# Spatial-gating value projection moved to the channel-major path, with PE transposes into the token-major buffer

A Trainium2 kernel in raw Bass, reviewed for correctness before it was run.

## The reference

~~~python
import jax, jax.numpy as jnp
from jax import lax
import numpy as np
D_MODEL = 1024
BATCH = 1
SEQ = 1024
DEPTH = 2
CHUNK = 64
BRANCH_WIDTH = D_MODEL // 2
N_BRANCHES = 4
HEAD_DIM = 64
N_Q_HEADS = BRANCH_WIDTH // HEAD_DIM
N_KV_HEADS = 2
Q_PER_KV = N_Q_HEADS // N_KV_HEADS
KV_WIDTH = N_KV_HEADS * HEAD_DIM
WINDOW = 128
WINDOW_CHUNKS = WINDOW // CHUNK
ROPE_THETA = 10000.0
POOL_WINDOWS = (2, 4, 8, 16)
N_POOL_GROUPS = len(POOL_WINDOWS)
POOL_GROUP = BRANCH_WIDTH // N_POOL_GROUPS
SGU_CHUNK = 128
N_SGU_GROUPS = 4
SGU_GROUP = BRANCH_WIDTH // N_SGU_GROUPS
CONV_WIDTH = 31
EPS = 1e-6
_SIZES = (
    BRANCH_WIDTH, KV_WIDTH, KV_WIDTH, BRANCH_WIDTH,
    BRANCH_WIDTH, BRANCH_WIDTH,
    BRANCH_WIDTH, BRANCH_WIDTH, BRANCH_WIDTH,
    BRANCH_WIDTH, BRANCH_WIDTH, BRANCH_WIDTH,
    N_BRANCHES * D_MODEL,
)
IN_WIDTH = int(sum(_SIZES))
SPLIT_POINTS = tuple(int(v) for v in np.cumsum(_SIZES)[:-1])
kernel_name = "hybrid_parallel_gated_streaming_block"
def rms_norm(x, g):
    xf = x.astype(jnp.float32)
    y = xf * lax.rsqrt(jnp.mean(xf * xf, axis=-1, keepdims=True) + EPS)
    return (y * g.astype(jnp.float32)).astype(x.dtype)
def layer_norm(x, g, b):
    xf = x.astype(jnp.float32)
    mu = jnp.mean(xf, axis=-1, keepdims=True)
    xc = xf - mu
    y = xc * lax.rsqrt(jnp.mean(xc * xc, axis=-1, keepdims=True) + EPS)
    return (y * g.astype(jnp.float32) + b.astype(jnp.float32)).astype(x.dtype)
def rope_tables(seq):
    pos = jnp.arange(seq, dtype=jnp.float32)
    inv = 1.0 / (ROPE_THETA ** (jnp.arange(0, HEAD_DIM, 2, dtype=jnp.float32) / HEAD_DIM))
    ang = pos[:, None] * inv[None, :]
    return jnp.cos(ang), jnp.sin(ang)
def apply_rope(x, cos, sin):
    xf = x.astype(jnp.float32)
    x1, x2 = jnp.split(xf, 2, axis=-1)
    c = cos[None, :, None, :]
    s = sin[None, :, None, :]
    return jnp.concatenate([x1 * c - x2 * s, x2 * c + x1 * s], axis=-1).astype(x.dtype)
def window_attention(q, k, v, sinks):
    B, S = q.shape[0], q.shape[1]
    nc = S // CHUNK
    qb = q.reshape(B, nc, CHUNK, N_KV_HEADS, Q_PER_KV, HEAD_DIM)
    pad = ((0, 0), ((WINDOW_CHUNKS - 1) * CHUNK, 0), (0, 0), (0, 0))
    kp = jnp.pad(k, pad).reshape(B, nc + WINDOW_CHUNKS - 1, CHUNK, N_KV_HEADS, HEAD_DIM)
    vp = jnp.pad(v, pad).reshape(B, nc + WINDOW_CHUNKS - 1, CHUNK, N_KV_HEADS, HEAD_DIM)
    kb = jnp.concatenate([kp[:, i:i + nc] for i in range(WINDOW_CHUNKS)], axis=2)
    vb = jnp.concatenate([vp[:, i:i + nc] for i in range(WINDOW_CHUNKS)], axis=2)
    scale = HEAD_DIM ** -0.5
    s = jnp.einsum('bcqhgd,bckhd->bchgqk', qb, kb,
                   preferred_element_type=jnp.float32) * scale
    key_chunk = (jnp.arange(nc)[:, None] - (WINDOW_CHUNKS - 1)
                 + (jnp.arange(WINDOW) // CHUNK)[None, :])
    valid = key_chunk >= 0
    s = jnp.where(valid[None, :, None, None, None, :], s, -jnp.inf)
    sink = sinks.astype(jnp.float32).reshape(N_KV_HEADS, Q_PER_KV)[None, None, :, :, None, None]
    m = jnp.maximum(jnp.max(s, axis=-1, keepdims=True), sink)
    p = jnp.exp(s - m)
    p = p / (jnp.sum(p, axis=-1, keepdims=True) + jnp.exp(sink - m))
    o = jnp.einsum('bchgqk,bckhd->bcqhgd', p.astype(vb.dtype), vb)
    return o.reshape(B, S, N_Q_HEADS * HEAD_DIM)
def multiscale_pool(p, w_mix, scale):
    B, S, C = p.shape
    pf = p.astype(jnp.float32)
    cs = jnp.cumsum(pf, axis=1)
    t = jnp.arange(1, S + 1, dtype=jnp.float32)
    outs = []
    for gi, w in enumerate(POOL_WINDOWS):
        lo, hi = gi * POOL_GROUP, (gi + 1) * POOL_GROUP
        c = cs[..., lo:hi]
        lag = jnp.pad(c, ((0, 0), (w, 0), (0, 0)))[:, :S]
        mean = (c - lag) / jnp.minimum(t, float(w))[None, :, None]
        outs.append(mean - pf[..., lo:hi])
    pooled = jnp.stack(outs, axis=2).astype(p.dtype)
    mixed = jnp.einsum('bsgc,gcd->bsgd', pooled, w_mix).reshape(B, S, C)
    return mixed * scale
def spatial_gating(u, v, ln_g, ln_b, w_s, b_s):
    B, S, C = u.shape
    v = layer_norm(v, ln_g, ln_b)
    n = S // SGU_CHUNK
    vb = v.reshape(B, n, SGU_CHUNK, N_SGU_GROUPS, SGU_GROUP)
    blk = jnp.arange(SGU_CHUNK) // CHUNK
    mask = blk[None, :] <= blk[:, None]
    w = jnp.where(mask[None], w_s, jnp.zeros_like(w_s))
    mixed = jnp.einsum('gij,bnjgc->bnigc', w, vb) + b_s.T[None, None, :, :, None]
    return u * mixed.reshape(B, S, C)
def conformer_conv(a, b, conv_w, conv_b, ln_g, ln_b):
    h = a * jax.nn.sigmoid(b)
    C = h.shape[-1]
    h = lax.conv_general_dilated(h, conv_w[:, None, :].astype(h.dtype), window_strides=(1,),
                                 padding=[(CONV_WIDTH - 1, 0)],
                                 dimension_numbers=('NWC', 'WIO', 'NWC'),
                                 feature_group_count=C) + conv_b
    h = layer_norm(h, ln_g, ln_b)
    return jax.nn.silu(h)
def hybrid_layer(x, cos, sin, norm_g, w_in, q_norm_g, k_norm_g, attn_sinks, pool_mix, pool_scale,
                 sgu_ln_g, sgu_ln_b, sgu_w, sgu_b, conv_w, conv_b, conv_ln_g, conv_ln_b,
                 w_branch, w_out):
    B, S, D = x.shape
    h = rms_norm(x, norm_g)
    proj = h @ w_in
    (q, k, v, z_a, p_in, z_b, u, v_sgu, z_c, glu_a, glu_b, z_d,
     merge) = jnp.split(proj, SPLIT_POINTS, axis=-1)
    q = apply_rope(rms_norm(q.reshape(B, S, N_Q_HEADS, HEAD_DIM), q_norm_g), cos, sin)
    k = apply_rope(rms_norm(k.reshape(B, S, N_KV_HEADS, HEAD_DIM), k_norm_g), cos, sin)
    v = v.reshape(B, S, N_KV_HEADS, HEAD_DIM)
    o_a = window_attention(q, k, v, attn_sinks)
    o_b = multiscale_pool(p_in, pool_mix, pool_scale)
    o_c = spatial_gating(u, v_sgu, sgu_ln_g, sgu_ln_b, sgu_w, sgu_b)
    o_d = conformer_conv(glu_a, glu_b, conv_w, conv_b, conv_ln_g, conv_ln_b)
    branches = jnp.stack([o_a * jax.nn.silu(z_a), o_b * jax.nn.silu(z_b),
                          o_c * jax.nn.silu(z_c), o_d * jax.nn.silu(z_d)], axis=2)
    branch_out = jnp.einsum('bsnw,nwd->bsnd', branches, w_branch)
    gates = jax.nn.sigmoid(merge.reshape(B, S, N_BRANCHES, D))
    mixed = jnp.sum(gates * branch_out, axis=2)
    return x + mixed @ w_out
def setup_inputs(seed: int = 0) -> dict:
    key = jax.random.key(seed)
    ks = jax.random.split(key, 20)
    f32 = jnp.float32
    nrm = lambda k, shape, s: jax.random.normal(k, shape, f32) * s
    L, W = DEPTH, BRANCH_WIDTH
    return {
        "x": nrm(ks[0], (BATCH, SEQ, D_MODEL), 1.0),
        "norm_g": 1.0 + nrm(ks[1], (L, D_MODEL), 0.05),
        "w_in": nrm(ks[2], (L, D_MODEL, IN_WIDTH), D_MODEL ** -0.5),
        "q_norm_g": 1.0 + nrm(ks[3], (L, HEAD_DIM), 0.05),
        "k_norm_g": 1.0 + nrm(ks[4], (L, HEAD_DIM), 0.05),
        "attn_sinks": nrm(ks[5], (L, N_Q_HEADS), 0.5),
        "pool_mix": nrm(ks[6], (L, N_POOL_GROUPS, POOL_GROUP, POOL_GROUP), POOL_GROUP ** -0.5),
        "pool_scale": 1.0 + nrm(ks[7], (L, W), 0.1),
        "sgu_ln_g": 1.0 + nrm(ks[8], (L, W), 0.05),
        "sgu_ln_b": nrm(ks[9], (L, W), 0.02),
        "sgu_w": nrm(ks[10], (L, N_SGU_GROUPS, SGU_CHUNK, SGU_CHUNK), SGU_CHUNK ** -0.5),
        "sgu_b": 1.0 + nrm(ks[11], (L, N_SGU_GROUPS, SGU_CHUNK), 0.1),
        "conv_w": nrm(ks[12], (L, CONV_WIDTH, W), CONV_WIDTH ** -0.5),
        "conv_b": nrm(ks[13], (L, W), 0.02),
        "conv_ln_g": 1.0 + nrm(ks[14], (L, W), 0.05),
        "conv_ln_b": nrm(ks[15], (L, W), 0.02),
        "w_branch": nrm(ks[16], (L, N_BRANCHES, W, D_MODEL), W ** -0.5),
        "w_out": nrm(ks[17], (L, D_MODEL, D_MODEL), D_MODEL ** -0.5),
    }
def reference(x, norm_g, w_in, q_norm_g, k_norm_g, attn_sinks, pool_mix, pool_scale,
              sgu_ln_g, sgu_ln_b, sgu_w, sgu_b, conv_w, conv_b, conv_ln_g, conv_ln_b,
              w_branch, w_out):
    cos, sin = rope_tables(x.shape[1])
    h = x
    for l in range(DEPTH):
        h = hybrid_layer(h, cos, sin, norm_g[l], w_in[l], q_norm_g[l], k_norm_g[l], attn_sinks[l],
                         pool_mix[l], pool_scale[l], sgu_ln_g[l], sgu_ln_b[l], sgu_w[l], sgu_b[l],
                         conv_w[l], conv_b[l], conv_ln_g[l], conv_ln_b[l], w_branch[l], w_out[l])
    return h
_drawn_inputs = setup_inputs
def setup_inputs(seed=0):
    import zlib
    import numpy as np
    out = dict(_drawn_inputs(seed))
    spreads = {}
    factors = {'q_norm_g': 8.0,
     'k_norm_g': 8.0,
     'attn_sinks': 8.0,
     'sgu_ln_g': 3.358,
     'sgu_ln_b': 7.84,
     'conv_b': 5.627,
     'conv_ln_g': 3.896,
     'conv_ln_b': 8.0}
    for name, (base, spread) in spreads.items():
        noise = np.random.default_rng([zlib.crc32(name.encode()), seed]).standard_normal(out[name].shape)
        drawn = base * np.exp(spread * noise) if base else spread * noise
        out[name] = __import__('jax').numpy.asarray(drawn.astype(out[name].dtype))
    for name, factor in factors.items():
        out[name] = (out[name] * factor).astype(out[name].dtype)
    return out
~~~

## The kernel before

This version passed the check below.

Parts that the change does not touch are left out, as marked.

~~~python
from contextlib import ExitStack
import concourse.bass as bass
from concourse import mybir
from concourse.alu_op_type import AluOpType as ALU
F32 = mybir.dt.float32
F32R = mybir.dt.float32r
ACT = mybir.ActivationFunctionType
AX = mybir.AxisListType
ds = bass.ds
P = 128
LAYERS = 2
D = 1024
SEQ = 1024
W = 512
HD = 64
CHUNK = 64
NCHUNK = SEQ // CHUNK
KT = D // P
WT = W // P
TT = SEQ // P
HALF = 512
NQT = 4
NPAIRS = TT * 2
TAPS = 31
PADC = TAPS + 1
POOL_W = (2, 4, 8, 16)
POOL_PAD = 16
H_TILES = [(), (0, 1), (2, 3), (4, 5), (6, 7), (), (), ()]
EPS = 1e-6
SCALE = HD ** -0.5
NEG = -1e30
S_GLU, S_VS, S_U, S_QKV, S_ZC, S_MC, S_ZA, S_MA, S_P, S_ZB, S_MB, S_ZD, S_MD, S_OUT, STEPS = (
    0, 8, 12, 16, 22, 26, 42, 46, 62, 66, 70, 86, 90, 106, 122)
PAIR = STEPS // 2
# ... lines 35 to 41 left out
UB = unit_bases()
UNITS = UB[STEPS]
UK = 4
UW = UK * P
SLOTS = 4
RAWS = 2
WARMUP = 16
HTMP = 4
C_G = 0
C_CW = C_G + KT
C_CB = C_CW + WT * TAPS
C_CLG = C_CB + WT
C_CLB = C_CLG + WT
C_PS = C_CLB + WT
C_SINK = C_PS + WT
C_N = C_SINK + 8
MAXS, NMAX, SDIFF, PSUM_, ESINK, DEN, RDEN = range(7)
R_G, R_B, R_BS, R_QK, R_N = 0, W, 2 * W, 3 * W, 3 * W + 2 * HD
def hybrid_block(nc, x, wstream, cols, rows, sgu_wt, pool_mix, rope, ident_in, mask_in, edge_in, out):
    ctx = ExitStack()
    with ctx:
        cursor = [(nc.sbuf_base + 63) // 64 * 64]
        def place(name, shape, dt, at=None):
            n = 4
            for v in shape[1:]:
# ... lines 67 to 72 left out
        def sem(name):
            return ctx.enter_context(nc.semaphore(name))
# ... lines 75 to 115 left out
        EV = [ev[:, p, POOL_PAD:POOL_PAD + SEQ] for p in range(2)]
# ... lines 117 to 135 left out
        acc = ctx.enter_context(nc.psum_tensor("acc", [P, 2, SEQ], F32))
        aux = ctx.enter_context(nc.psum_tensor("aux", [P, 2, SEQ], F32))
# ... lines 138 to 145 left out
        hi_split = sem("hi_split")
        unit_split = sem("unit_split")
        unit_used = sem("unit_used")
        acc_read = [sem(f"acc_read{p}") for p in range(2)]
        consts_made = sem("consts_made")
        par_ready = sem("par_ready")
        tok_summed = sem("tok_summed")
        rms_root = sem("rms_root")
        rms_diag = sem("rms_diag")
        rms_spread = sem("rms_spread")
        h_scaled = sem("h_scaled")
        h_hi = sem("h_hi")
        h_ready = sem("h_ready")
        v_made = sem("v_made")
        v_read = sem("v_read")
        turned = sem("turned")
        turn_read = sem("turn_read")
        sgu_var = sem("sgu_var")
        sgu_root = sem("sgu_root")
        vs_ready = sem("vs_ready")
        sgu_mixed = sem("sgu_mixed")
        sgu_read = sem("sgu_read")
        z_taken = sem("z_taken")
        gated = sem("gated")
        qk_meansq = sem("qk_meansq")
        qk_root = sem("qk_root")
        roped = sem("roped")
# ... lines 173 to 203 left out
        block = ctx.enter_context(nc.Block())
        def used(L, s, k=0):
            return L * UNITS + (UB[s] + k)
        def settle(eng):
            eng.sem_inc(settled, 1)
        def wait_read(eng, L, s, more=0):
            eng.wait_ge(acc_read[s % 2], L * PAIR + more + (s // 2 + 2))
        @block.sync
        def _(sp):
# ... lines 213 to 221 left out
            with sp.Fori(1, LAYERS * UNITS // RAWS) as b:
                for i in range(RAWS):
                    sp.wait_ge(unit_split, b * RAWS + (i - RAWS + 1))
                    sp.dma_start(raw[:, i, :], wstream[b * RAWS + i]).then_inc(raw_loaded[i], 16)
        @block.gpsimd
        def _(pool):
            def split(i, loads, n, first):
                pool.wait_ge(raw_loaded[i % RAWS], loads * 16)
                if not first:
                    pool.wait_ge(unit_used, n - (SLOTS - 1))
                    settle(pool)
                nc.gpsimd.tensor_scalar(whi[:, i, :], raw[:, i % RAWS, :], 1.0, 0.0, ALU.mult,
                                        ALU.add).then_inc(hi_split, 1)
                pool.wait_ge(hi_split, n + 1)
                nc.gpsimd.tensor_tensor(wlo[:, i, :], raw[:, i % RAWS, :],
                                        whi[:, i, :].bitcast(F32), ALU.subtract).then_inc(unit_split, 1)
            for i in range(SLOTS):
                split(i, i // RAWS + 1, i, True)
# ... lines 240 to 243 left out
        def _(pe):
            def unit(L, u, slot, kbase, p, src, first, last, halves=(0, 1), done=1):
                hi, lo = src
                pe.wait_ge(unit_split, L * UNITS + u + 1)
                for k in range(UK):
                    wh = whi[:, slot, k * P:(k + 1) * P]
# ... lines 250 to 257 left out
                if done:
                    mm.then_inc(unit_used, done)
            H = (hhi, hlo)
            B = (bhi, blo)
            def project(L, s, between=None, su=0, sr=0, halves=(0, 1), mixed=None):
                p = s % 2
                pe.wait_ge(acc_read[p], L * PAIR + sr + (s // 2 + 1))
                if mixed is not None:
                    pe.wait_ge(mix_ready, L * 2 * KT + (mixed * KT + UK))
# ... lines 267 to 271 left out
                unit(L, UB[s] + 1 + su, (UB[s] + 1) % SLOTS, UK, p, H, False, True, halves)
            def projects(L, s0, n, halves=(0, 1), mixed=None):
                with pe.Fori(0, n // 2) as it:
                    for i in range(2):
                        project(L, s0 + i, None, it * 4, it, halves, mixed)
            def first_tiles(L):
                for n in range(4):
                    p, k = n // 2, n % 2
                    if k == 0:
                        pe.wait_ge(acc_read[p], L * PAIR + 1)
                    pe.wait_ge(h_ready, L * 2 * KT + (k + 1) * UK)
                    unit(L, n, n, k * UK, p, H, k == 0, k == 1, (0,), 0)
# ... lines 284 to 289 left out
            def token_sums(stage, t):
                pe.wait_ge(xsq_added, stage * KT + KT)
                for n in range(TT // 2):
                    mm = nc.tensor.matmul(aux[:, 0, n:n + 1], sumsq[:, t * HALF + n * P:t * HALF + (n + 1) * P],
                                          ones[:, 0:1], start=True, stop=True)
                mm.then_inc(tok_summed, 1)
            def spread(stage, t):
                pe.wait_ge(rms_diag, stage + 1)
                nc.tensor.matmul(aux[:, 1, t * HALF:(t + 1) * HALF], ones[:],
                                 diag[:].rearrange("p n c -> p (n c)"),
                                 start=True, stop=True).then_inc(rms_spread, 1)
            def merge(L, s0, nb, attention=None):
                with pe.Fori(0, 2) as it:
                    for i in range(4):
                        s = s0 + 2 * i
                        if attention:
                            attention(0, it, i)
                        project(L, s, None, it * 12, it * 4)
                        if attention:
                            attention(1, it, i)
                        pe.wait_ge(gated, L * 16 + 4 * nb)
                        pe.wait_ge(acc_read[1], L * PAIR + it * 4 + (s // 2 + 1))
                        unit(L, UB[s + 1] + it * 12, UB[s + 1] % SLOTS, 0, 1, B, True, True)
                        if attention:
                            attention(2, it, i)
            def turn(L, n, prev):
                p = n % 2
                prev()
                for t in range(TT):
                    mm = nc.tensor.transpose(aux[:, p, t * P:(t + 1) * P],
                                             EV[p][:, t * P:(t + 1) * P], ident[:])
                mm.then_inc(turned, 1)
            def token_major_v(L):
                for k in range(KT):
                    slot = (UB[S_VS] + k) % SLOTS
                    pe.wait_ge(unit_split, L * UNITS + UB[S_VS] + k + 1)
                    for t in (range(4, 12) if k == 0 else range(TT)):
                        t = t % TT
                        if k == 0 and t in (0, 2):
                            pe.wait_ge(acc_read[t // 2], L * PAIR + (S_VS // 2 + 1))
                        banks = acc if t < 4 else aux
                        dst = banks[:, t % 4 // 2, t % 2 * HALF:(t % 2 + 1) * HALF]
                        for n, (m, w) in enumerate(((hhi, whi), (hlo, whi), (hhi, wlo))):
                            mm = nc.tensor.matmul(dst, m[:, k, t * P:(t + 1) * P], w[:, slot, :],
                                                  start=k == 0 and n == 0, stop=k == KT - 1 and n == 2)
                        if k == KT - 1 and t in (1, 3, 5):
                            mm.then_inc(v_made, 1)
                    mm.then_inc(unit_used, 1)
            def turn_qkv(L, j):
                def prev():
                    wait_read(pe, L, S_QKV + j)
                    if j >= 2:
                        pe.wait_ge(rot_read, L * 5 + (j - 1))
                    else:
                        pe.wait_ge(sgu_read, L * 4 + 4)
                turn(L, j, prev)
            def turn_rot(L, j):
                pe.wait_ge(roped, L * 5 + (j + 1))
                for t in range(TT):
                    mm = nc.tensor.transpose(aux[:, j % 2, t * P:(t + 1) * P],
                                             rot[:, j % 2, t * P:(t + 1) * P], ident[:])
                mm.then_inc(rot_turned, 1)
            def attention(L):
                def stage(which, it, i):
                    n0 = L * KT + it * 4 + i
                    if which == 0:
                        pe.wait_ge(staged, L * (KT + 1) + it * 4 + (i + 1))
                        if i == 0:
                            pe.wait_ge(rot_read, L * 5 + 5)
                            pe.wait_ge(turn_read, L * 6 + 6)
                        for n in range(4):
                            e, jp = n // 2, n % 2
                            for g in range(2):
                                mm = nc.tensor.matmul(
                                    aux[:, 0, g * HALF + n * P:g * HALF + (n + 1) * P],
                                    qs[g * HD:(g + 1) * HD, e, 2 * jp:2 * jp + 2, :],
                                    ks[g * HD:(g + 1) * HD, e, :], start=True, stop=True)
                        mm.then_inc(scored, 1)
                    elif which == 1:
                        pe.wait_ge(normed, n0 + 1)
                        pe.wait_ge(o_ready, n0 + 1)
                        for n in range(8):
                            mm = nc.tensor.transpose(aux[:, 1, n * P:(n + 1) * P], prob[:, n, :], ident[:])
                        mm.then_inc(p_turned, 1)
                    else:
                        pe.wait_ge(pt_ready, n0 + 1)
                        for e in range(2):
                            for g in range(2):
                                n = 4 * g + 2 * e
                                mm = nc.tensor.matmul(
                                    aux[g * HD:(g + 1) * HD, 1, e * 4 * CHUNK:(e + 1) * 4 * CHUNK],
                                    vst[:, (i % 2) * 2 + e, g * HD:(g + 1) * HD],
                                    probt[:, n:n + 2, :], start=True, stop=True)
                        mm.then_inc(pv_done, 1)
                return stage
            def ones_sum(src, p, done):
                for t in range(2):
                    mm = nc.tensor.matmul(aux[:, p, t * HALF:(t + 1) * HALF], ones[:],
                                          src[:, t * HALF:(t + 1) * HALF], start=True, stop=True)
                mm.then_inc(done, 1)
            def pool_mix_tile(L, j):
                pe.wait_ge(pooled_ready, L * WT + (j + 1))
                if j >= 2:
                    pe.wait_ge(ob_ready, L * WT + (j - 1))
                for t in range(2):
                    mm = nc.tensor.matmul(aux[:, j % 2, t * HALF:(t + 1) * HALF], pmix[:, j, :],
                                          pooled[:, j % 2, t * HALF:(t + 1) * HALF],
                                          start=True, stop=True)
                mm.then_inc(pool_mixed, 1)
            def sgu_mix(L, groups):
                if groups[0] == 0:
                    pe.wait_ge(vs_ready, L + 1)
                    pe.wait_ge(v_read, L * 2 + 2)
                for g in groups:
                    if g >= 2:
                        pe.wait_ge(sgu_read, L * 4 + (g - 1))
                    for n in range(TT):
                        mm = nc.tensor.matmul(aux[:, g % 2, n * P:(n + 1) * P],
                                              vs[:, n, g * P:(g + 1) * P], sgt[:, g, :],
                                              start=True, stop=True)
                    mm.then_inc(sgu_mixed, 1)
            pe.wait_ge(consts_made, 1)
            pe.wait_ge(xsq_added, 2)
            for _ in range(WARMUP):
                nc.tensor.matmul(acc[:, 1, 0:P], ones[:], ones[:], start=True, stop=True)
            token_sums(0, 0)
            spread(0, 0)
            for k in range(KT):
                pe.wait_ge(xsq_ready, KT + k + 1)
                nc.tensor.matmul(aux[:, 1, HALF:SEQ], ones[:], EV[k % 2][:, 0:HALF],
                                 start=k == 0, stop=k == KT - 1).then_inc(x_summed, 1)
            pe.wait_ge(const_loaded, 48)
            with pe.Fori(0, LAYERS) as L:
                first_tiles(L)
                projects(L, S_GLU + 2, 6)
                token_major_v(L)
                for j in range(4):
                    project(L, S_U + j)
                for j in range(6):
                    project(L, S_QKV + j, (lambda j=j: turn_qkv(L, j - 1)) if j else
                            (lambda: sgu_mix(L, (0, 1))))
                    if j == 0:
                        sgu_mix(L, (2, 3))
                    if j >= 2:
                        turn_rot(L, j - 2)
                for j in range(4):
                    project(L, S_ZC + j, (lambda: turn_qkv(L, 5)) if j == 0 else None)
                    if j == 0:
                        turn_rot(L, 4)
                merge(L, S_MC, 1, attention(L))
# ... lines 440 to 470 left out
        def _(act):
            def evac(L, s, dst, func, su=0):
                act.wait_ge(unit_used, L * UNITS + UB[s + 1] + su)
                nc.scalar.activation(dst, acc[:, s % 2, :], func).then_inc(acc_read[s % 2], 1)
            def take_z(L, zi, s0, i, it=0):
                act.wait_ge(z_taken, L * 12 + it * 2 + (zi * 4 + i + 1))
                evac(L, s0 + i, EV[(s0 + i) % 2], ACT.Silu, it * 4)
            def gates(L, s0, n_taken, d0=0, d1=KT):
                if n_taken:
                    act.wait_ge(z_taken, L * 12 + n_taken + 2)
                with act.Fori(d0, d1) as d:
                    act.wait_ge(acc_read[1], L * PAIR + d + (s0 // 2 + 1))
                    act.wait_ge(unit_used, L * UNITS + d * 3 + (UB[s0] + 2))
                    nc.scalar.activation(EV[0], acc[:, 0, :], ACT.Sigmoid).then_inc(acc_read[0], 1)
            def rms_stage(stage):
                act.wait_ge(tok_summed, stage + 1)
                nc.scalar.activation(rms[:], aux[:, 0, 0:TT // 2], ACT.Sqrt, bias=epst[:],
                                     scale=1.0 / D).then_inc(rms_root, 1)
            def h_rounded(stage, t, k, it=0):
                act.wait_ge(h_scaled, stage * KT + it + (k + 1))
                settle(act)
                nc.scalar.activation(hhi[:, ds(it + k, 1), t * HALF:(t + 1) * HALF], htmp[:, k % HTMP, :],
                                     ACT.Copy).then_inc(h_hi, 1)
            act.sem_inc(acc_read[0], 1)
            act.sem_inc(acc_read[1], 1)
# ... lines 496 to 524 left out
            with act.Fori(0, LAYERS) as L:
                nc.scalar.activation(par[:], allp[:].rearrange("p l n -> p (l n)")[:, ds(L * C_N, C_N)],
                                     ACT.Copy).then_inc(par_ready, 1)
                rms_stage(L * 2 + 1)
                with act.Fori(0, KT // HTMP) as it:
                    for i in range(HTMP):
                        h_rounded(L * 2 + 1, 1, i, it * HTMP)
                act.dma_start(rowb[:], rows[ds(L, 1), :].partition_broadcast(P)).then_inc(rows_loaded, 16)
                act.dma_start(sgt[:], sgu_wt[ds(L, 1)]).then_inc(rows_loaded, 16)
                act.wait_ge(h_ready, L * 2 * KT + 2 * KT)
                act.dma_start(cosb[:], rope[0]).then_inc(rope_loaded, 16)
                act.dma_start(sinb[:], rope[1]).then_inc(rope_loaded, 16)
                with act.Fori(0, WT) as j:
                    act.wait_ge(acc_read[1], L * PAIR + j + 1)
                    act.wait_ge(unit_used, L * UNITS + j * 4 + 2)
                    nc.scalar.activation(EV[0], acc[:, 0, :], ACT.Sigmoid).then_inc(acc_read[0], 1)
                act.wait_ge(acc_read[1], L * PAIR + (S_VS // 2 + 1))
                for p in range(2):
                    act.wait_ge(v_made, L * 3 + (p + 1))
                    nc.scalar.activation(vs[:, 2 * p:2 * p + 2, :].rearrange("p t c -> p (t c)"),
                                         acc[:, p, :], ACT.Copy).then_inc(acc_read[p], 2)
                for j in range(4):
                    evac(L, S_U + j, oc[:, j, :], ACT.Copy)
                    if j == 2:
                        act.wait_ge(sgu_var, L + 1)
                        nc.scalar.activation(st[:, 0, :], mv[:, :, 1], ACT.Sqrt,
                                             bias=epst[:]).then_inc(sgu_root, 1)
                def take_turned(j):
                    act.wait_ge(turned, L * 6 + (j + 1))
                    if j == 5:
                        nc.scalar.activation(vt[:], aux[:, 1, :], ACT.Copy).then_inc(turn_read, 1)
                        return
                    if j:
                        act.wait_ge(roped, L * 5 + j)
                    nc.scalar.activation(tok[:], aux[:, j % 2, :], ACT.Copy)
                    nc.scalar.activation(sqt[:], aux[:, j % 2, :], ACT.Square).then_inc(turn_read, 1)
                    act.wait_ge(qk_meansq, L * 5 + (j + 1))
                    nc.scalar.activation(stq[:, 1, :], stq[:, 0, :], ACT.Sqrt, bias=epst[:],
                                         scale=1.0 / HD).then_inc(qk_root, 1)
                def take_rotated(j):
                    act.wait_ge(rot_turned, L * 5 + (j + 1))
                    dst = kt[:] if j == NQT else qo[:, j, :]
                    nc.scalar.activation(dst, aux[:, j % 2, :], ACT.Copy).then_inc(rot_read, 1)
                for j in range(7):
                    if j:
                        take_turned(j - 1)
                    if j < 6:
                        if j >= 2:
                            act.wait_ge(turned, L * 6 + (j - 1))
                        evac(L, S_QKV + j, EV[j % 2], ACT.Copy)
                    else:
                        take_z(L, 0, S_ZC, 0)
                    if j >= 2:
                        take_rotated(j - 2)
                def stage_qk(m, prev):
                    for e in range(2):
                        nc.scalar.activation(qs[:, e, :, :],
                                             qo[:, :, ds(m * P + e * CHUNK, CHUNK)], ACT.Copy)
                    nc.scalar.activation(ks[:, 0, 0:CHUNK], kt[:, ds(m * P, CHUNK)], ACT.Copy)
                    nc.scalar.activation(ks[:, 0, CHUNK:P], kt[:, ds(prev * CHUNK, CHUNK)], ACT.Copy)
                    nc.scalar.activation(ks[:, 1, :], kt[:, ds(m * P, P)], ACT.Copy).then_inc(staged, 1)
                for j in range(1, 4):
                    if j == 3:
                        act.wait_ge(rot_read, L * 5 + 5)
                        stage_qk(0, NCHUNK - 1)
                    take_z(L, 0, S_ZC, j)
                act.wait_ge(z_taken, L * 12 + (4 + 2))
                act.wait_ge(turn_read, L * 6 + 6)
                with act.Fori(0, 2) as it:
                    for i in range(4):
                        s = S_MC + 2 * i
                        pt = it * (-4) + 7 if i == 0 else it * 4 + (i - 1)
                        v0 = (i % 2) * 2
                        nc.scalar.activation(vst[0:CHUNK, v0, :], vt[0:CHUNK, ds(it * 4 + i, 1), :], ACT.Copy)
                        nc.scalar.activation(vst[CHUNK:P, v0, :], vt[CHUNK:P, ds(pt, 1), :], ACT.Copy)
                        nc.scalar.activation(vst[:, v0 + 1, :], vt[:, ds(it * 4 + i, 1), :], ACT.Copy)
                        act.wait_ge(rowmax, L * KT + it * 4 + (i + 1))
                        for n in range(8):
                            nc.scalar.activation(
                                prob[:, n, :], aux[:, 0, n * P:(n + 1) * P], ACT.Exp,
                                bias=st[:, NMAX, n:n + 1], scale=SCALE, accum_out=st[:, PSUM_, n:n + 1])
                        nc.scalar.activation(st[:, ESINK, :], st[:, SDIFF, :], ACT.Exp).then_inc(probs_ready, 1)
                        if i < 3:
                            stage_qk(it * 4 + (i + 1), it * 8 + (2 * i + 1))
                        else:
                            stage_qk(it * (-4) + 4, 7)
                        act.wait_ge(acc_read[1], L * PAIR + it * 4 + (s // 2 + 1))
                        act.wait_ge(unit_used, L * UNITS + it * 12 + (UB[s] + 2))
                        nc.scalar.activation(EV[0], acc[:, 0, :], ACT.Sigmoid).then_inc(acc_read[0], 1)
                wait_read(act, L, S_ZA - 1)
                with act.Fori(0, 2) as it:
                    for i in range(2):
                        take_z(L, 1, S_ZA, i, it)
                gates(L, S_MA, 8)
                act.wait_ge(unit_used, used(L, S_P))
                act.dma_start(pmix[:], pool_mix[ds(L, 1)]).then_inc(mix_loaded, 16)
                act.dma_start(edge[:], edge_in).then_inc(mix_loaded, 16)
# ... lines 622 to 660 left out
                def mix_rounded(t, d0, d1):
                    with act.Fori(d0, d1) as d:
                        act.wait_ge(merged, L * (KT + 1) + d + 1 + t)
                        settle(act)
                        nc.scalar.activation(hhi[:, ds(d, 1), t * HALF:(t + 1) * HALF],
                                             xm[:, ds(d, 1), t * HALF:(t + 1) * HALF],
                                             ACT.Copy).then_inc(mix_hi, 1)
                act.wait_ge(unit_used, used(L, S_MD + 2 * KT - 1))
                settle(act)
                mix_rounded(0, 0, KT - 2)
# ... lines 671 to 673 left out
                def new_x(t, i, it=0):
                    s = S_OUT + t * KT + i
                    here = xm[:, ds(it * 2 + i, 1), t * HALF:(t + 1) * HALF]
                    act.wait_ge(acc_read[i % 2], L * PAIR + it + (s // 2 + 2))
                    act.dma_start(out_v[:, ds(it * 2 + i, 1), t * HALF:(t + 1) * HALF],
                                  here).then_inc(x_stored, 16)
                    act.wait_ge(xsq_added, L * 2 * KT + it * 2 + (2 * KT + t * KT + i - 1))
                    settle(act)
                    nc.scalar.activation(EV[i % 2][:, 0:HALF], here, ACT.Square).then_inc(xsq_ready, 1)
                with act.Fori(0, KT // 2) as it:
                    for i in range(2):
# ... lines 685 to 692 left out
        def _(dve):
# ... lines 694 to 735 left out
            def square_added(n, t, i):
                dve.wait_ge(xsq_ready, n)
                half = sumsq[:, t * HALF:(t + 1) * HALF]
                add(half, half, EV[i][:, 0:HALF]).then_inc(xsq_added, 1)
                dve.drain()
            allf = allp[:].rearrange("p l n -> p (l n)")
            def gate_loop(L, src, s0):
                with dve.Fori(0, 2) as it:
                    for i in range(2):
                        s = s0 + i
                        dve.wait_ge(acc_read[i], L * PAIR + it + (s // 2 + 2))
                        gate_tile(L, src, EV[i], it * 2 + i, it * 2 + i)
            def merge_tile(L, s0, d, tmp, done=None):
                dve.drain()
                dve.wait_ge(acc_read[0], L * PAIR + d + (s0 // 2 + 2))
                dve.wait_ge(unit_used, L * UNITS + d * 3 + (UB[s0] + 3))
                if tmp is None:
                    mul(xm[:, ds(d, 1), :], EV[0], acc[:, 1, :]).then_inc(acc_read[1], 1)
                    return
                mul(tmp, EV[0], acc[:, 1, :]).then_inc(acc_read[1], 1)
                dve.drain()
                last = add(xm[:, ds(d, 1), :], xm[:, ds(d, 1), :], tmp)
# ... lines 758 to 760 left out
            SW = PADC + SEQ
# ... lines 762 to 787 left out
                h_group(0, 0, 0, k)
            with dve.Fori(0, LAYERS) as L:
                rms_invert(L * 2 + 1)
                with dve.Fori(0, KT // HTMP) as it:
                    h_group(L * C_N, L * 2 + 1, 1, it * HTMP)
                dve.wait_ge(par_ready, L + 1)
                nc.vector.tensor_scalar(nsink[:], par[:, C_SINK:C_SINK + 8], -1.0, None, ALU.mult)
                with dve.Fori(0, WT) as j:
                    dve.wait_ge(acc_read[0], L * PAIR + j + 2)
                    dve.wait_ge(unit_used, L * UNITS + j * 4 + 4)
                    mul(convf[:, ds(j * SW + (SW + PADC), SEQ)], acc[:, 1, :],
                        EV[0]).then_inc(acc_read[1], 1)
                for p in range(2):
                    if p == 0:
                        dve.wait_ge(v_made, L * 3 + 3)
                    else:
                        dve.wait_ge(unit_used, used(L, S_U))
                    nc.vector.tensor_copy(vs[:, 4 + 2 * p:6 + 2 * p, :].rearrange("p t c -> p (t c)"),
                                          aux[:, p, :]).then_inc(v_read, 1)
                wait_read(dve, L, S_VS + 2)
                wait_read(dve, L, S_VS + 3)
                settle(dve)
                dve.drain()
                for t in range(TT):
                    nc.vector.bn_stats(stv[:, t, :], vs[:, t, :])
                dve.drain()
                for t in range(TT):
                    last = nc.vector.bn_aggr(mv[:, t, :], stv[:, t, :])
                last.then_inc(sgu_var, 1)
                dve.wait_ge(rows_loaded, L * 32 + 32)
                nc.vector.memset(sgt[CHUNK:P, :, 0:CHUNK], 0.0)
                dve.wait_ge(rope_loaded, L * 32 + 32)
                for q in range(2):
                    for n, (t, half) in enumerate(((cosb, 0), (sinb, 1), (cosb, 1), (sinb, 0))):
                        g0 = R_QK + q * HD + half * (HD // 2)
                        g = rowb[:, g0:g0 + HD // 2].unsqueeze(1).to_broadcast([P, TT, HD // 2])
# ... lines 824 to 833 left out
                add(vs[:], vs[:], rowb[:, R_B:R_B + W].unsqueeze(1).to_broadcast([P, TT, W])
                    ).then_inc(vs_ready, 1)
                wait_read(dve, L, S_U + 2)
                wait_read(dve, L, S_U + 3)
                for g in range(4):
                    dve.wait_ge(sgu_mixed, L * 4 + (g + 1))
                    bs = rowb[:, R_BS + g * P:R_BS + (g + 1) * P].unsqueeze(1).to_broadcast([P, TT, P])
                    add(stmp[:].rearrange("p (n i) -> p n i", i=P),
                        aux[:, g % 2, :].rearrange("p (n i) -> p n i", i=P), bs).then_inc(sgu_read, 1)
                    dve.drain()
                    mul(oc[:, g, :], stmp[:], oc[:, g, :])
                    dve.drain()
                v4 = tok[:].rearrange("p (t h a d) -> p t h a d", t=TT, h=2, a=2)
                f1 = rt1[:].rearrange("p (t h d) -> p t h d", t=TT, h=2)
                f2 = rt2[:].rearrange("p (t h d) -> p t h d", t=TT, h=2)
                for j in range(5):
                    dve.drain()
                    tab = [ropeb[:, j // NQT, n, :, :].unsqueeze(2).to_broadcast([P, TT, 2, HD // 2])
                           for n in range(4)]
                    r4 = rot[:, j % 2, :].rearrange("p (t h a d) -> p t h a d", t=TT, h=2, a=2)
                    dve.wait_ge(turn_read, L * 6 + (j + 1))
                    nc.vector.tensor_reduce(stq[:, 0, :], sqt[:].rearrange("p (n d) -> p n d", d=HD),
                                            AX.X, ALU.add).then_inc(qk_meansq, 1)
                    dve.wait_ge(qk_root, L * 5 + (j + 1))
                    nc.vector.reciprocal(stq[:, 1, :], stq[:, 1, :])
                    dve.drain()
                    tn = tok[:].rearrange("p (n d) -> p n d", d=HD)
                    mul(tn, tn, stq[:, 1, :].unsqueeze(2).to_broadcast([P, NPAIRS, HD]))
                    dve.drain()
                    if j >= 2:
                        dve.wait_ge(rot_turned, L * 5 + (j - 1))
                    mul(f1, v4[:, :, :, 0, :], tab[0])
                    mul(f2, v4[:, :, :, 1, :], tab[1])
# ... lines 867 to 874 left out
                with dve.Fori(0, 2) as it:
                    for i in range(4):
# ... lines 877 to 901 left out
                        nc.vector.tensor_copy(probt[:].rearrange("p n q -> p (n q)"),
                                              aux[:, 1, :]).then_inc(pt_ready, 1)
                        dve.wait_ge(pv_done, n0 + 1)
                        nc.vector.tensor_copy(
# ... lines 906 to 919 left out
                for j, w in enumerate(POOL_W):
# ... lines 921 to 942 left out
                    nc.vector.tensor_tensor(pooled[:, j % 2, 0:POOL_PAD], pooled[:, j % 2, 0:POOL_PAD],
                                            EV[j % 2][:, 0:POOL_PAD], ALU.subtract).then_inc(pooled_ready, 1)
                dve.wait_ge(ob_ready, L * WT + WT)
                settle(dve)
# ... lines 947 to 970 left out
                nc.vector.memset(sumsq[:], 0.0)
                dve.wait_ge(unit_used, used(L, S_ZD))
                for j in range(WT):
                    wait_read(dve, L, S_ZD + j)
# ... lines 975 to 985 left out
                with dve.Fori(0, KT - 2) as d:
                    mix_rest(0, d)
                dve.wait_ge(acc_read[0], L * PAIR + (KT - 1 + S_MD // 2 + 2))
                dve.wait_ge(unit_used, used(L, S_MD + 2 * KT))
                for t in range(2):
                    here = (slice(None), slice(t * HALF, (t + 1) * HALF))
                    last = mul(cv[WT][here], EV[0][here], acc[:, 1, t * HALF:(t + 1) * HALF])
                    if t == 1:
                        last.then_inc(acc_read[1], 1)
                    dve.drain()
                    add(xm[:, KT - 1, t * HALF:(t + 1) * HALF], xm[:, KT - 1, t * HALF:(t + 1) * HALF],
# ... lines 997 to 1000 left out
                with dve.Fori(0, KT) as d:
                    mix_rest(1, d)
                def new_x(t, i, it=0, between=None):
                    s = S_OUT + t * KT + i
                    dve.wait_ge(unit_used, L * UNITS + it * 4 + UB[s + 1])
                    here = (slice(None), ds(it * 2 + i, 1), slice(t * HALF, (t + 1) * HALF))
                    add(xm[here], acc[:, i % 2, t * HALF:(t + 1) * HALF],
                        xin[here]).then_inc(acc_read[i % 2], 1)
                    if between:
                        between()
# ... lines 1011 to 1032 left out
def kernel(**inputs):
# ... lines 1034 to 1038 left out
    def pair_cols(base, j):
        return np.concatenate([np.arange(base + j * HD, base + (j + 1) * HD),
                               np.arange(base + (j + 4) * HD, base + (j + 5) * HD)])
    def plain(base, j):
        return np.arange(base + j * P, base + (j + 1) * P)
    def units(w):
        k = w.shape[0] // W
        return w.reshape(k, UK, P, P).transpose(0, 2, 1, 3).reshape(k, P, UW)
    perm = np.concatenate([pair_cols(0, j) for j in range(4)])
    stream = []
    for l in range(LAYERS):
        w_in, w_br, w_out = a["w_in"][l], a["w_branch"][l], a["w_out"][l]
        def proj(cols):
            stream.append(units(w_in[:, cols]))
        def merge(n):
            wb = w_br[n][perm] if n == 0 else w_br[n]
            for d in range(KT):
                proj(plain(merge0 + n * D, d))
                stream.append(units(wb[:, d * P:(d + 1) * P]))
        for j in range(4):
            proj(plain(at["gb"], j))
            proj(plain(at["ga"], j))
        stream.append(w_in[:, at["vs"]:at["vs"] + W].reshape(KT, P, W))
        for j in range(4):
            proj(plain(at["u"], j))
        for j in range(4):
            proj(pair_cols(at["q"], j))
        proj(plain(at["k"], 0))
        proj(plain(at["v"], 0))
        for j in range(4):
            proj(plain(at["zc"], j))
        merge(2)
        for j in range(4):
            proj(pair_cols(at["za"], j))
        merge(0)
        for n in ("p", "zb"):
            for j in range(4):
                proj(plain(at[n], j))
        merge(1)
        for j in range(4):
# ... lines 1079 to 1117 left out
    args = [nc.dram_tensor(k, v.shape, mybir.dt.from_np(v.dtype), kind="ExternalInput").ap()
            for k, v in arrays.items()]
    res = nc.dram_tensor("out", (D, SEQ), F32, kind="ExternalOutput").ap()
# ... lines 1121 to 1124 left out
~~~

## The change

The four value tiles of the spatial gating branch are now projected like every other tile: weights stationary, channels on the partitions, two units per step. ScalarE evacuates each tile to `EV`, TensorE transposes it into `aux` in the middle of the next projection, and VectorE copies the transposed tile into its channel block of `vs`. The transposes share the q/k/v semaphores `turned` and `turn_read`, which now count ten per layer instead of six. The special token-major matmul routine and its two semaphores go away, and the weight stream packs these columns in the ordinary unit layout.

~~~diff
--- before.py
+++ after.py
@@ -155,10 +155,8 @@
         rms_spread = sem("rms_spread")
         h_scaled = sem("h_scaled")
         h_hi = sem("h_hi")
         h_ready = sem("h_ready")
-        v_made = sem("v_made")
-        v_read = sem("v_read")
         turned = sem("turned")
         turn_read = sem("turn_read")
         sgu_var = sem("sgu_var")
         sgu_root = sem("sgu_root")
@@ -318,32 +316,22 @@
                 for t in range(TT):
                     mm = nc.tensor.transpose(aux[:, p, t * P:(t + 1) * P],
                                              EV[p][:, t * P:(t + 1) * P], ident[:])
                 mm.then_inc(turned, 1)
-            def token_major_v(L):
-                for k in range(KT):
-                    slot = (UB[S_VS] + k) % SLOTS
-                    pe.wait_ge(unit_split, L * UNITS + UB[S_VS] + k + 1)
-                    for t in (range(4, 12) if k == 0 else range(TT)):
-                        t = t % TT
-                        if k == 0 and t in (0, 2):
-                            pe.wait_ge(acc_read[t // 2], L * PAIR + (S_VS // 2 + 1))
-                        banks = acc if t < 4 else aux
-                        dst = banks[:, t % 4 // 2, t % 2 * HALF:(t % 2 + 1) * HALF]
-                        for n, (m, w) in enumerate(((hhi, whi), (hlo, whi), (hhi, wlo))):
-                            mm = nc.tensor.matmul(dst, m[:, k, t * P:(t + 1) * P], w[:, slot, :],
-                                                  start=k == 0 and n == 0, stop=k == KT - 1 and n == 2)
-                        if k == KT - 1 and t in (1, 3, 5):
-                            mm.then_inc(v_made, 1)
-                    mm.then_inc(unit_used, 1)
+            def turn_v(L, j):
+                def prev():
+                    wait_read(pe, L, S_VS + j)
+                    if j >= 2:
+                        pe.wait_ge(turn_read, L * 10 + (j - 1))
+                turn(L, j, prev)
             def turn_qkv(L, j):
                 def prev():
                     wait_read(pe, L, S_QKV + j)
                     if j >= 2:
                         pe.wait_ge(rot_read, L * 5 + (j - 1))
                     else:
                         pe.wait_ge(sgu_read, L * 4 + 4)
-                turn(L, j, prev)
+                turn(L, 4 + j, prev)
             def turn_rot(L, j):
                 pe.wait_ge(roped, L * 5 + (j + 1))
                 for t in range(TT):
                     mm = nc.tensor.transpose(aux[:, j % 2, t * P:(t + 1) * P],
@@ -355,9 +343,9 @@
                     if which == 0:
                         pe.wait_ge(staged, L * (KT + 1) + it * 4 + (i + 1))
                         if i == 0:
                             pe.wait_ge(rot_read, L * 5 + 5)
-                            pe.wait_ge(turn_read, L * 6 + 6)
+                            pe.wait_ge(turn_read, L * 10 + 10)
                         for n in range(4):
                             e, jp = n // 2, n % 2
                             for g in range(2):
                                 mm = nc.tensor.matmul(
@@ -398,9 +386,9 @@
                 mm.then_inc(pool_mixed, 1)
             def sgu_mix(L, groups):
                 if groups[0] == 0:
                     pe.wait_ge(vs_ready, L + 1)
-                    pe.wait_ge(v_read, L * 2 + 2)
+                    pe.wait_ge(turn_read, L * 10 + 4)
                 for g in groups:
                     if g >= 2:
                         pe.wait_ge(sgu_read, L * 4 + (g - 1))
                     for n in range(TT):
@@ -421,11 +409,12 @@
             pe.wait_ge(const_loaded, 48)
             with pe.Fori(0, LAYERS) as L:
                 first_tiles(L)
                 projects(L, S_GLU + 2, 6)
-                token_major_v(L)
                 for j in range(4):
-                    project(L, S_U + j)
+                    project(L, S_VS + j, (lambda j=j: turn_v(L, j - 1)) if j else None)
+                for j in range(4):
+                    project(L, S_U + j, (lambda: turn_v(L, 3)) if j == 0 else None)
                 for j in range(6):
                     project(L, S_QKV + j, (lambda j=j: turn_qkv(L, j - 1)) if j else
                             (lambda: sgu_mix(L, (0, 1))))
                     if j == 0:
@@ -538,20 +527,20 @@
                     act.wait_ge(acc_read[1], L * PAIR + j + 1)
                     act.wait_ge(unit_used, L * UNITS + j * 4 + 2)
                     nc.scalar.activation(EV[0], acc[:, 0, :], ACT.Sigmoid).then_inc(acc_read[0], 1)
                 act.wait_ge(acc_read[1], L * PAIR + (S_VS // 2 + 1))
-                for p in range(2):
-                    act.wait_ge(v_made, L * 3 + (p + 1))
-                    nc.scalar.activation(vs[:, 2 * p:2 * p + 2, :].rearrange("p t c -> p (t c)"),
-                                         acc[:, p, :], ACT.Copy).then_inc(acc_read[p], 2)
+                for j in range(4):
+                    if j >= 2:
+                        act.wait_ge(turned, L * 10 + (j - 1))
+                    evac(L, S_VS + j, EV[j % 2], ACT.Copy)
                 for j in range(4):
                     evac(L, S_U + j, oc[:, j, :], ACT.Copy)
                     if j == 2:
                         act.wait_ge(sgu_var, L + 1)
                         nc.scalar.activation(st[:, 0, :], mv[:, :, 1], ACT.Sqrt,
                                              bias=epst[:]).then_inc(sgu_root, 1)
                 def take_turned(j):
-                    act.wait_ge(turned, L * 6 + (j + 1))
+                    act.wait_ge(turned, L * 10 + (j + 5))
                     if j == 5:
                         nc.scalar.activation(vt[:], aux[:, 1, :], ACT.Copy).then_inc(turn_read, 1)
                         return
                     if j:
@@ -568,10 +557,9 @@
                 for j in range(7):
                     if j:
                         take_turned(j - 1)
                     if j < 6:
-                        if j >= 2:
-                            act.wait_ge(turned, L * 6 + (j - 1))
+                        act.wait_ge(turned, L * 10 + (4 if j < 2 else j + 3))
                         evac(L, S_QKV + j, EV[j % 2], ACT.Copy)
                     else:
                         take_z(L, 0, S_ZC, 0)
                     if j >= 2:
@@ -588,9 +576,9 @@
                         act.wait_ge(rot_read, L * 5 + 5)
                         stage_qk(0, NCHUNK - 1)
                     take_z(L, 0, S_ZC, j)
                 act.wait_ge(z_taken, L * 12 + (4 + 2))
-                act.wait_ge(turn_read, L * 6 + 6)
+                act.wait_ge(turn_read, L * 10 + 10)
                 with act.Fori(0, 2) as it:
                     for i in range(4):
                         s = S_MC + 2 * i
                         pt = it * (-4) + 7 if i == 0 else it * 4 + (i - 1)
@@ -796,18 +784,13 @@
                     dve.wait_ge(acc_read[0], L * PAIR + j + 2)
                     dve.wait_ge(unit_used, L * UNITS + j * 4 + 4)
                     mul(convf[:, ds(j * SW + (SW + PADC), SEQ)], acc[:, 1, :],
                         EV[0]).then_inc(acc_read[1], 1)
-                for p in range(2):
-                    if p == 0:
-                        dve.wait_ge(v_made, L * 3 + 3)
-                    else:
-                        dve.wait_ge(unit_used, used(L, S_U))
-                    nc.vector.tensor_copy(vs[:, 4 + 2 * p:6 + 2 * p, :].rearrange("p t c -> p (t c)"),
-                                          aux[:, p, :]).then_inc(v_read, 1)
-                wait_read(dve, L, S_VS + 2)
-                wait_read(dve, L, S_VS + 3)
-                settle(dve)
+                for j in range(4):
+                    dve.wait_ge(turned, L * 10 + (j + 1))
+                    nc.vector.tensor_copy(vs[:, :, j * P:(j + 1) * P],
+                                          aux[:, j % 2, :].rearrange("p (t c) -> p t c", c=P)
+                                          ).then_inc(turn_read, 1)
                 dve.drain()
                 for t in range(TT):
                     nc.vector.bn_stats(stv[:, t, :], vs[:, t, :])
                 dve.drain()
@@ -850,9 +833,9 @@
                     dve.drain()
                     tab = [ropeb[:, j // NQT, n, :, :].unsqueeze(2).to_broadcast([P, TT, 2, HD // 2])
                            for n in range(4)]
                     r4 = rot[:, j % 2, :].rearrange("p (t h a d) -> p t h a d", t=TT, h=2, a=2)
-                    dve.wait_ge(turn_read, L * 6 + (j + 1))
+                    dve.wait_ge(turn_read, L * 10 + (j + 5))
                     nc.vector.tensor_reduce(stq[:, 0, :], sqt[:].rearrange("p (n d) -> p n d", d=HD),
                                             AX.X, ALU.add).then_inc(qk_meansq, 1)
                     dve.wait_ge(qk_root, L * 5 + (j + 1))
                     nc.vector.reciprocal(stq[:, 1, :], stq[:, 1, :])
@@ -1057,11 +1040,11 @@
                 stream.append(units(wb[:, d * P:(d + 1) * P]))
         for j in range(4):
             proj(plain(at["gb"], j))
             proj(plain(at["ga"], j))
-        stream.append(w_in[:, at["vs"]:at["vs"] + W].reshape(KT, P, W))
-        for j in range(4):
-            proj(plain(at["u"], j))
+        for n in ("vs", "u"):
+            for j in range(4):
+                proj(plain(at[n], j))
         for j in range(4):
             proj(pair_cols(at["q"], j))
         proj(plain(at["k"], 0))
         proj(plain(at["v"], 0))
~~~

## The check

The check is the build for the chip, then a run in the instruction-level simulator with its race detector on. The run must end, and the outputs must be finite and agree with the reference within bounds. The ways it can end:

A. it passes
B. a data race: two accesses to the same memory (SBUF, PSUM or DRAM) that nothing orders, a PSUM bank conflict among them
C. a semaphore race: a wait that different increments can meet, or an increment or clear that is not ordered with a wait and can change what the wait sees
D. deadlock or hang: instructions wait on each other for ever, whether the build finds the cycle, the simulator stops, or the run times out
E. NaN or inf turns up in an output or on the way
F. wrong values: finite, but they differ from the reference by more than the check allows
G. a read of memory that was never written or still holds another tile's data, or an access out of bounds
H. the build refuses the kernel: no space, an operand or instruction that the hardware rules do not allow, or a check of the builder such as low-precision accumulation
I. the chip stops the program with an error

## The review, before the run

**Weight units.** The old routine incremented `unit_used` once per k, eight times. Four `project` calls now increment it twice each, again eight. The host emits `units(w_in[:, cols])` for "vs" and then "u": 4 × 2 units each, in step order S_VS=8, S_U=12. The slot and split counts do not move.

**`acc_read`.** After GLU both semaphores stand at L*61+5. ScalarE used to add 2 to each; now four `evac` calls add 1 on alternating p, so both still reach 7. `project` waits are 5, 5, 6, 6 for steps 8 to 11, then 7 for step 12. All match.

**`EV` as staging.**
- EV[0] was last read by the GLU multiply. The kept `act.wait_ge(acc_read[1], L * PAIR + (S_VS // 2 + 1))` covers it.
- Evacuations j=2 and 3 wait for `turned` ≥ 1 and 2, the transposes of tiles 0 and 1.
- QKV evacuations 0 and 1 wait for `turned` ≥ 4, so tiles 2 and 3 have been read. Later ones wait for j+3, i.e. 5 for j=2, which is `turn_qkv(0)`. Correct.
- EV[1] is written earlier in the layer than before. Its earlier readers include the `square_added` reads and the prologue `x_summed` matmuls. `tok_summed` orders the former, and `unit_used` after in-order PE work orders the latter.

**`aux`.** `turn_v(0)` and `turn_v(1)` write both halves with no wait on earlier readers. The old routine also wrote all of `aux` unguarded, and earlier, after the same `h_ready` waits. Tiles 2 and 3 wait for `turn_read` ≥ 1 and 2, DVE's copies of tiles 0 and 1. `sgu_mix` waits for 4. PE writes one half (two banks) while DVE reads the other, so no bank is shared. The transposes run between the units of an `acc` group in other banks, as `turn_qkv` already did.

**`turned` and `turn_read`.** PE makes 4+6 increments of `turned`. `turn_read` gets 4 from DVE and 6 from ScalarE. Two engines on one semaphore deserve suspicion. ScalarE's first increment needs `turned` ≥ L*10+5. That needs `turn_qkv(0)`, which waits for `sgu_read` = 4, issued by DVE after all four copies. In the next layer DVE's copies follow PE work behind the attention wait on L*10+10. The increments are therefore totally ordered. `take_turned` uses j+5, rope uses j+5, and the attention waits use 10; all agree. `turn(L, 4 + j, prev)` keeps the parity of j.

**Deadlock.** `turn_v(3)` sits inside the first U projection. It needs the evacuation of step 11 (`unit_used` 24, `turned` ≥ 2) and `turn_read` ≥ 2, all produced earlier. DVE's fourth copy then allows `sgu_var`, which ScalarE awaits only after evacuating U tile 2. PE does not stand behind that wait until `sgu_mix`. No cycle.

**Layout.** The transpose of `EV[p][:, t*P:(t+1)*P]` puts token on the partition and channel on the column. The copy to `vs[:, :, j*P:(j+1)*P]` viewed as "p t c" fills token tile t, channel block j. Every byte of `vs` is written before `bn_stats`.

**`vs` ordering.** DVE now writes all of `vs`, and `dve.drain()` stands before `bn_stats`. The dropped `wait_read` pair and `settle(dve)` guarded ScalarE's half, which no longer exists. Last layer's `sgu_mix` reads are behind `turned`.

**Numerics and rules.** The same three-product split is used, and the fp32 transpose through `ident` is already used for q, k and v. The Trainium skill's page on PSUM allows VectorE to read fp32 there, and the copy has only one PSUM input.

**Least trusted.** The earlier write of EV[1], because the placement lines are left out and a buffer could share its bytes. `cosb` and `sinb` are live then; their wait on `h_ready` suggests they lie over h-stage scratch. That scratch appears to coexist with the `EV` squares, so an overlap looks unlikely. An old `L * 6` count or a use of `v_made` in omitted lines would also break it, but every visible use was updated.

Chances: A 86, B 5, C 2, D 2, E 0.5, F 2, G 0.5, H 1.5, I 0.5.

Forecast: A

## The result

The version passed the check.

## Why

The run ended with the race detector on and its outputs agreed with the reference. The printed lines account for this as follows.

**Staging in `EV`.** ScalarE writes four value tiles into two slots. In the new loop, `act.wait_ge(turned, L * 10 + (j - 1))` holds tile 2 until one transpose is counted, and tile 3 until two are. Those are the transposes that read the slots being overwritten. In the other direction, `wait_read(pe, L, S_VS + j)` asks `acc_read` for 6, 6, 7, 7. The evacuations raise the two semaphores from 5 to 7 in that order. The q/k/v tiles then wait for 4, 4, 5, 6 and on.

**The two halves of `aux`.** Transposes 2 and 3 reuse the halves of transposes 0 and 1. `pe.wait_ge(turn_read, L * 10 + (j - 1))` asks for VectorE's copies 1 and 2 first. Without that line TensorE could write a half that VectorE was still copying, a race in the same banks (not run). Before `sgu_mix` the wait is `pe.wait_ge(turn_read, L * 10 + 4)`, so all four copies are out.

**One `turn_read`, two engines.** VectorE makes increments 1 to 4 of a layer and ScalarE 5 to 10. They cannot mix. ScalarE's first needs `act.wait_ge(turned, L * 10 + (j + 5))`, which comes from `turn_qkv(L, 0)`. That transpose waits for `sgu_read` at 4, and VectorE gives it only after its copies. TensorE reaches the next layer's transposes only after `pe.wait_ge(turn_read, L * 10 + 10)`.

**Renumbering.** The same offset had to reach every consumer. Had `take_turned` kept `j + 1`, the value transposes would have met its first four waits. ScalarE could then have read `aux` before the q tile was there (not run). A multiplier of 6 left in any of these waits would have made its target four too low in the second layer, so that it could pass early (not run).

**Totals.** `unit_used` gains 8 over the section both before (once for each of eight k) and after (twice for each of four steps). `acc_read` gains 2 on each side both ways. No later wait on these two semaphores needs a new number.

**Layout.** A transpose of a token block of `EV` leaves tokens on partitions and 128 channels on columns. The copy to `vs[:, :, j * P:(j + 1) * P]` with the view "p t c" fills channel block j of every token tile. The host now sends these columns through `proj`, the form that `project` reads. Changing one without the other would have multiplied the wrong weights (not run).

**Accumulation.** The transposes run through the hook of a projection whose sums are open in `acc`. They write `aux`, which occupies other banks. The Trainium skill's page on PSUM says that a first matmul clears bits only in its own bank and quadrants, so the open sums keep theirs. The q/k/v tiles already used the same hook.

**Not settled.** The placement lines are left out, so the printed code does not show which buffers share bytes with EV[1]. The run reported no race there, but the exact order rests on inference. The run also does not show whether every added wait is needed: the `turned` waits before q/k/v evacuations are followed by a `unit_used` wait that later TensorE work fulfils.

## On a chip

The run settles order and values in the simulator; no run on a chip is shown, so fp32r rounding and real timing stay open. The Trainium skill's page on PSUM says that two engines in one bank and quadrant at once raise an error on the chip, and by the code TensorE and VectorE work in different halves of `aux`, hence different banks, when they overlap here.

## The review in hindsight

The forecast was right. The step that decided it was the treatment of `turn_read` as a semaphore with two producers. The review did not stop at the sum 4+6. It followed ScalarE's first increment back through `turned` at 5, `turn_qkv(0)` and `sgu_read` at 4 to VectorE's last copy, and then closed the boundary between layers with the attention wait on 10. That chain is what keeps any wait from being met by the wrong engine's increments.

It also checked the waits with numbers instead of noting that they had been edited: `acc_read` 5 to 7, `unit_used` 24, `turned` 4 and 5. It named its main gap, the bytes around EV[1], and tied it to lines left out. The run shows no fault there. No real flaw stands out.

## What to carry to other kernels

When new work joins an existing semaphore, check three things: the per-layer multiplier, the offset of each old wait, and the position of the new increments before or after the old ones. If two engines then increment it and a wait could be met by the wrong engine's increments, find a chain that orders each engine's increments against the other's, within a pass and across the loop boundary too. When a step changes its route, compare its total increments on every shared semaphore before and after, and check that the host layout changed with it.
